# A change to a kernel

A Trainium2 kernel in Tile. Each change is traced through the code before it is run; then its result is given, and at the end why.

## The inputs

From the reference program:

~~~python
D_MODEL = 2048
BATCH = 1
SEQ = 256
DEPTH = 1
GROUP_WIDTH = D_MODEL // 4
GDN_HEAD_DIM = 128
GDN_HEADS = GROUP_WIDTH // GDN_HEAD_DIM
HGRN_HEAD_DIM = 128
HGRN_HEADS = GROUP_WIDTH // HGRN_HEAD_DIM
S5_CH = 16
S5_GROUPS = GROUP_WIDTH // S5_CH
S5_STATE = 64
LRU_BLOCKS = 8
LRU_BLOCK_DIM = GROUP_WIDTH // LRU_BLOCKS
LRU_C = 8.0
CONV_WIDTH = 4
CHUNK = 64
D_FF = ((8 * D_MODEL // 3 + 255) // 256) * 256
PLE_DIM = 256
DN_ALPHA = (2 * DEPTH) ** 0.25
DN_BETA = (8 * DEPTH) ** -0.25
LN_EPS = 1e-5
RMS_EPS = 1e-6
IN_SPLIT = (3 * GROUP_WIDTH, GROUP_WIDTH, GDN_HEADS, GDN_HEADS,
            GROUP_WIDTH, GROUP_WIDTH, GROUP_WIDTH, GROUP_WIDTH,
            GROUP_WIDTH,
            GROUP_WIDTH, GROUP_WIDTH)
IN_COLS = sum(IN_SPLIT)
kernel_name = 'hybrid_parallel_heads_gdn_hgrn2_s5_rglru'
~~~

The reference program's inputs, by name, type and shape:

~~~text
x: float32 [1, 256, 2048]
p: float32 [1, 1, 256, 256]
ln_g: float32 [1, 4, 2048]
ln_b: float32 [1, 4, 2048]
ffn_wi: float32 [1, 2, 2048, 11264]
ffn_wo: float32 [1, 2, 5632, 2048]
mix_w_in: float32 [1, 2048, 5640]
mix_w_out: float32 [1, 2048, 2048]
gdn_conv_w: float32 [1, 4, 1536]
gdn_A_log: float32 [1, 4]
gdn_dt_bias: float32 [1, 4]
gdn_norm_g: float32 [1, 128]
hgrn_lb_logits: float32 [1, 512]
hgrn_norm_g: float32 [1, 128]
s5_lam_re: float32 [1, 32, 64]
s5_lam_im: float32 [1, 32, 64]
s5_log_dt: float32 [1, 32]
s5_B_re: float32 [1, 32, 64, 16]
s5_B_im: float32 [1, 32, 64, 16]
s5_C_re: float32 [1, 32, 16, 64]
s5_C_im: float32 [1, 32, 16, 64]
s5_D: float32 [1, 512]
s5_glu_w: float32 [1, 512, 512]
s5_glu_b: float32 [1, 512]
lru_conv_w: float32 [1, 4, 512]
lru_conv_b: float32 [1, 512]
lru_wa: float32 [1, 8, 64, 64]
lru_ba: float32 [1, 512]
lru_wx: float32 [1, 8, 64, 64]
lru_bx: float32 [1, 512]
lru_param: float32 [1, 512]
branch_norm_g: float32 [1, 2, 512]
ple_w: float32 [1, 256, 2048]
ple_gate_w: float32 [1, 2048, 2048]
~~~

## The kernel

This version passes the check below. Parts that the changes do not touch are left out, as marked.

~~~python
import math
from contextlib import ExitStack
import concourse.bass as bass
import concourse.tile as tile
from concourse import mybir
from concourse._compat import with_exitstack
F32 = mybir.dt.float32
F32R = mybir.dt.float32r
AF = mybir.ActivationFunctionType
ALU = mybir.AluOpType
PSUM = bass.MemoryType.PSUM
D = 2048
KD = 16
DFF = 5632
NJ = 11
KF = 44
ALPHA = 2.0 ** 0.25
LN_EPS = 1e-5
RMS_EPS = 1e-6
NSLOT = 43
class Build:
    def __init__(self, ctx, tc, a, out):
        self.ctx, self.tc, self.nc, self.a, self.out = ctx, tc, tc.nc, a, out
        self.S = ctx.enter_context(tc.tile_pool(name="S", bufs=NSLOT))
        self.P = ctx.enter_context(tc.tile_pool(name="P", bufs=8, space=PSUM))
        self.C = ctx.enter_context(tc.tile_pool(name="C", bufs=1))
        self.W = ctx.enter_context(tc.tile_pool(name="W", bufs=2))
        self.uid = 0
        self.bg = []
# ... lines 30 to 35 left out
        self.flags = set()
        self.cnt = {}
    def nm(self, s):
        self.uid += 1
        return f"{s}{self.uid}"
    def slot(self, shape, dt=F32, name="s"):
        n = 1
        for d in shape:
            n *= d
        t = self.S.tile([128, 1024], dt, tag="s", name=self.nm(name))
        v = t[:, :n]
        if len(shape) == 2:
            v = v.rearrange("p (a b) -> p a b", a=shape[0])
        elif len(shape) == 3:
            v = v.rearrange("p (a b c) -> p a b c", a=shape[0], b=shape[1])
        return v
    def bank(self, shape=(512,), name="ps"):
        t = self.P.tile([128, 512], F32, tag="p", name=self.nm(name))
        n = 1
        for d in shape:
            n *= d
        v = t[:, :n]
        if len(shape) == 2:
            v = v.rearrange("p (a b) -> p a b", a=shape[0])
        return v
    def work(self, n, tag, dt=F32, bufs=None):
        return self.W.tile([128, n], dt, tag=tag, name=self.nm(tag), bufs=bufs)
    def t2(self, a=0):
        t = self.W.tile([128, 512], F32, tag="t2", name=self.nm("t2"), bufs=8)
        return t.rearrange("p (a b) -> p a b", a=a) if a else t
    def wait(self, *keys):
        while not all(k in self.flags for k in keys):
            yield
    def y_done(self, key):
        self.cnt[key] = self.cnt.get(key, 0) + 1
    def tick(self, n=1):
        for _ in range(n):
            for g in list(self.bg):
                try:
                    next(g)
                except StopIteration:
                    self.bg.remove(g)
    def drain(self):
        while self.bg:
            self.tick()
    def budget(self, split, raw):
        self.n_split, self.n_raw = split, raw
    def load_w(self, n):
        for _ in range(n):
            src = self.wq[self.pd]
            t = self.slot((1024,), F32, "wr")
            dst = t.rearrange("p (a b) -> p a b", a=2) if len(src.shape) == 3 else t
            self.nc.sync.dma_start(out=dst, in_=src)
            self.raw[self.pd] = t
            self.pd += 1
# ... lines 91 to 106 left out
    def get(self):
        i = self.pg
        self.pg += 1
        self.pump()
        return self.hilo.pop(i)
    def mm3(self, ps, xhi, xlo, whi, wlo, first, last):
        mm = self.nc.tensor.matmul
        mm(ps, lhsT=xhi, rhs=whi, start=first, stop=False)
        mm(ps, lhsT=xhi, rhs=wlo, start=False, stop=False)
        mm(ps, lhsT=xlo, rhs=whi, start=False, stop=last)
    def setup(self):
        nc, C = self.nc, self.C
        self.ident = C.tile([128, 128], F32, name="ident")
        nc.sync.dma_start(out=self.ident, in_=self.a["cst"][:, 0:128])
        self.nhalf = C.tile([128, 1], F32, name="nhalf")
        nc.vector.memset(self.nhalf, -0.5)
        warm = C.tile([128, 1], F32, name="warm")
        self.act(warm, self.nhalf, AF.Silu)
    def load_gb(self, i):
        g = [self.slot((1024,), F32, "g") for _ in range(2)]
        b = [self.slot((1024,), F32, "b") for _ in range(2)]
        for h in range(2):
            for t, s in ((g[h], self.a["ln_g"]), (b[h], self.a["ln_b"])):
                self.nc.scalar.dma_start(out=t, in_=s[0, i:i + 1, h * 1024:(h + 1) * 1024].partition_broadcast(128))
        return g, b
    def xpart(self, T, n):
        return self.x[T][n // 2][:, (n % 2) * 512:(n % 2) * 512 + 512]
    def evac(self, T, n, ps, st):
        nc = self.nc
        xs = self.xpart(T, n)
        nc.vector.scalar_tensor_tensor(out=xs, in0=xs, scalar=ALPHA, in1=ps, op0=ALU.mult, op1=ALU.add)
        nc.vector.bn_stats(out=st[:, n * 6:n * 6 + 6], in_=xs)
    def ln_gen(self, T, st, gb, last=False):
        nc = self.nc
        mv = self.work(2, "mv")
        nc.vector.bn_aggr(out=mv, in_=st)
        rs = self.work(2, "rs")
        nc.vector.tensor_scalar(out=rs[:, 0:1], in0=mv[:, 1:2], scalar1=LN_EPS, scalar2=None, op0=ALU.add)
        nc.gpsimd.tensor_tensor(out=rs[:, 1:2], in0=rs[:, 0:1], in1=self.nhalf, op=ALU.pow)
        g, b = gb
        def apply(n):
            xs = self.xpart(T, n)
            sl = slice((n % 2) * 512, (n % 2) * 512 + 512)
            nc.vector.scalar_tensor_tensor(out=xs, in0=xs, scalar=mv[:, 0:1], in1=g[n // 2][:, sl], op0=ALU.subtract, op1=ALU.mult)
            nc.vector.scalar_tensor_tensor(out=xs, in0=xs, scalar=rs[:, 1:2], in1=b[n // 2][:, sl], op0=ALU.mult, op1=ALU.add)
            if last:
                nc.sync.dma_start(out=self.out[0, T * 128:(T + 1) * 128, n * 512:(n + 1) * 512], in_=xs)
        if last:
            for n in range(4):
                apply(n)
            return
        apply(0)
        apply(1)
        yield
        if T:
            yield
        for n in range(4):
            self.xt_piece(T, n)
            if n < 2:
                apply(n + 2)
            yield
    def new_xt(self):
        self.xh = [self.slot((4, 256), F32R, "xh") for _ in range(4)]
        self.xl = [self.slot((4, 256), F32R, "xl") for _ in range(4)]
    def xt_piece(self, T, n):
        nc = self.nc
        xs = self.xpart(T, n)
        ps = self.bank((4, 128), "xtp")
        for c in range(4):
            nc.tensor.transpose(ps[:, c], xs[:, c * 128:(c + 1) * 128], self.ident)
        hi = self.xh[n][:, :, T * 128:(T + 1) * 128]
        nc.scalar.copy(out=hi, in_=ps)
        nc.vector.tensor_tensor(out=self.xl[n][:, :, T * 128:(T + 1) * 128], in0=ps, in1=hi.bitcast(F32), op=ALU.subtract)
    def xT(self, T, k):
        s = slice(T * 128, (T + 1) * 128)
        return self.xh[k // 4][:, k % 4, s], self.xl[k // 4][:, k % 4, s]
    def hT(self, T, k):
        s = slice(T * 128, (T + 1) * 128)
        return self.hh[k // 4][:, k % 4, s], self.hl[k // 4][:, k % 4, s]
    def q_ffn(self, i):
        wi = self.a["ffn_wi"][0, i].rearrange("k (g f) -> k g f", g=2)
        for j in range(NJ):
            for k in range(KD):
                self.wq.append(wi[k * 128:(k + 1) * 128, :, j * 512:(j + 1) * 512])
        self.q_down(self.a["ffn_wo"][0, i], KF, 4)
    def q_down(self, w, K, last):
        order = [(k, h) for k in range(K - last) for h in range(2)] + [(k, h) for h in range(2) for k in range(K - last, K)]
        for k, h in order:
            self.wq.append(w[k * 128:(k + 1) * 128, h * 1024:(h + 1) * 1024])
    def groups(self, n, first, last=()):
        rest = n - sum(first) - sum(last)
        return list(first) + [1] * rest + list(last)
    def ffn(self, i, lead):
        nc = self.nc
        self.hh, self.hl = [], []
        def h_gen(j, T, pg, pu):
            sil = self.t2()
            nc.scalar.activation(out=sil, in_=pg, func=AF.Silu)
            h = self.t2()
            nc.vector.scalar_tensor_tensor(out=h, in0=sil, scalar=0.5, in1=pu, op0=ALU.mult, op1=ALU.mult)
            yield
            yield
            ps = self.bank((4, 128), "hT")
            for c in range(4):
                nc.tensor.transpose(ps[:, c], h[:, c * 128:(c + 1) * 128], self.ident)
            s = slice(T * 128, (T + 1) * 128)
            hi = self.hh[j][:, :, s]
            nc.scalar.copy(out=hi, in_=ps)
            nc.vector.tensor_tensor(out=self.hl[j][:, :, s], in0=ps, in1=hi.bitcast(F32), op=ALU.subtract)
        for j in range(NJ):
            self.budget(*((4, 3) if j < 7 else (3, 3) if j < 10 else (2, 3)))
            if j == 1:
                self.pool_mod = 0
            gs = self.groups(KD, lead if j == 0 else ())
            ps = [None, None]
            k0 = 0
            for gi, gn in enumerate(gs):
                wt = []
                for T in range(2):
                    if k0 == 0:
                        ps[T] = [self.bank(), self.bank()]
                    for kk in range(gn):
                        if T == 0:
                            wt.append(self.get())
                        k = k0 + kk
                        xhi, xlo = self.xT(T, k)
                        whi, wlo = wt[kk]
                        for g in range(2):
                            s = slice(g * 512, g * 512 + 512)
                            self.mm3(ps[T][g], xhi, xlo, whi[:, s], wlo[:, s], k == 0, k == KD - 1)
                        self.tick()
                    if k0 + gn == KD:
                        if T == 0:
                            self.hh.append(self.slot((4, 256), F32R, "hh"))
                            self.hl.append(self.slot((4, 256), F32R, "hl"))
                        self.bg.append(h_gen(j, T, *ps[T]))
                k0 += gn
        self.down(KF, self.hT, [2], [4], i * 2)
    def down(self, K, lhs, first, last, li, final=False, evac=None):
        gs = self.groups(K, first, last)
        ps = [None, None]
        st = [self.work(24, "st") for _ in range(2)]
        k0 = 0
        gb = None
        for gi, gn in enumerate(gs):
            end = k0 + gn == K
            if gi == len(gs) - 10:
                gb = self.load_gb(li)
                self.budget(8, 3)
                if li == 0:
                    self.beta_dec()
            if gi == len(gs) - 6:
                self.pool_mod = 2
            if end:
                self.drain()
                self.pool_mod = 1
                self.budget(4, 3)
                if not final:
                    self.new_xt()
            wt = []
            for T in range(2):
                if k0 == 0:
                    if T:
                        self.drain() if K == KF else None
                    ps[T] = [self.bank() for _ in range(4)]
                if not end:
                    for kk in range(gn):
                        if T == 0:
# ... lines 275 to 295 left out
    def small(self, shape, name="m"):
        n = 1
        for d in shape:
            n *= d
        t = self.C.tile([128, n], F32, name=self.nm(name))
        if len(shape) == 2:
            t = t.rearrange("p (a b) -> p a b", a=shape[0])
        return t
    def tt(self, out, a, b, op, eng=None):
        (eng or self.nc.vector).tensor_tensor(out=out, in0=a, in1=b, op=op)
    def mul(self, out, a, b, eng=None):
        self.tt(out, a, b, ALU.mult, eng)
    def add(self, out, a, b, eng=None):
        self.tt(out, a, b, ALU.add, eng)
    def sub(self, out, a, b, eng=None):
        self.tt(out, a, b, ALU.subtract, eng)
    def ts(self, out, a, s1, s2, op0, op1):
        self.nc.vector.tensor_scalar(out=out, in0=a, scalar1=s1, scalar2=s2, op0=op0, op1=op1)
    def stt(self, out, a, s, b, op0, op1):
        self.nc.vector.scalar_tensor_tensor(out=out, in0=a, scalar=s, in1=b, op0=op0, op1=op1)
    def act(self, out, a, f, **kw):
        self.nc.scalar.activation(out=out, in_=a, func=f, **kw)
    def load_x(self):
        nc = self.nc
        self.x = [[self.slot((1024,), F32, "x") for _ in range(2)] for _ in range(2)]
        def ld(T, n):
            nc.sync.dma_start(out=self.xpart(T, n), in_=self.a["x"][0, T * 128:(T + 1) * 128, n * 512:(n + 1) * 512])
        for n in range(4):
            ld(0, n)
            self.load_w(1)
        for n in range(4):
            self.load_w(1)
            ld(1, n)
        self.new_xt()
        def gen():
            for n in range(4):
                self.xt_piece(1, n)
                yield
        for n in range(4):
            self.xt_piece(0, n)
        self.bg.append(gen())
    def load_params(self):
        nc, a = self.nc, self.a
        self.chp = self.small((96,), "chp")
        nc.gpsimd.dma_start(out=self.chp, in_=a["chp"])
        self.row = self.small((264,), "row")
        nc.gpsimd.dma_start(out=self.row, in_=a["row"].partition_broadcast(128))
        self.sI = self.C.tile([16, 8], F32, name="sI")
        nc.gpsimd.dma_start(out=self.sI, in_=a["cst"][0:16, 2240:2248])
        self.ones = self.small((128,), "ones")
        nc.vector.memset(self.ones, 1.0)
        self.eps_rms = self.small((1,), "epsr")
        nc.vector.memset(self.eps_rms, RMS_EPS)
    def ch(self, i):
        return self.chp[:, i:i + 4]
    def softplus(self, x, n):
        W = lambda: self.small((n,), "sp")
# ... lines 353 to 355 left out
        self.act(e, e, AF.Exp, scale=-1.0)
# ... lines 357 to 375 left out
    def prep_small(self):
        nc = self.nc
        lbl = self.ch(92)
        e, r, self.lb, self.oml = (self.small((4,), "lb") for _ in range(4))
        for _ in range(12):
            yield
        self.sub(e, lbl, lbl)
        yield
        self.act(e, e, AF.Exp)
        yield
        nc.vector.reciprocal(out=r, in_=e)
        yield
        self.mul(e, e, r)
        yield
        self.sub(self.lb, e, e)
        yield
        self.ts(self.oml, self.lb, -1.0, 1.0, ALU.mult, ALU.add)
        yield
        np_ = self.small((4,), "np")
        self.ts(np_, self.ch(76), -1.0, None, ALU.mult, ALU.bypass)
        sp = yield from self.softplus(np_, 4)
        self.la8 = self.small((4,), "la8")
        self.ts(self.la8, sp, -8.0, None, ALU.mult, ALU.bypass)
        self.p8 = self.small((4,), "p8")
        self.ts(self.p8, sp, 8.0, None, ALU.mult, ALU.bypass)
        yield
        self.eA = self.small((4,), "eA")
        self.act(self.eA, self.row[:, 0:4], AF.Exp)
        yield
    def s5_prep(self):
        nc, a = self.nc, self.a
        S = lambda *sh: self.small(sh, "s5")
# ... lines 408 to 413 left out
        for _ in range(12):
# ... lines 415 to 417 left out
        MAGIC = 12582912.0
# ... lines 419 to 425 left out
        def rnd(n, v):
            self.ts(n, v, I2PI, MAGIC, ALU.mult, ALU.add)
            yield
            self.ts(n, n, MAGIC, None, ALU.subtract, ALU.bypass)
            yield
# ... lines 431 to 444 left out
        yield
        def sincos(cs, sn, hs, m, n, ph):
            sh = [128, cs.shape[1], 16] if cs.shape[2] == 16 else [128, 16, cs.shape[2]]
            if cs.shape[2] == 16:
# ... lines 449 to 478 left out
        self.act(th, x, AF.Tanh, scale=0.5)
# ... lines 480 to 507 left out
        cs, sn, ph, n2 = (self.slot((16, 64), F32, "s5t") for _ in range(4))
# ... lines 509 to 517 left out
        BC = self.slot((1024,), F32, "bc")
# ... lines 519 to 521 left out
        for _ in range(8):
# ... lines 523 to 543 left out
        def table():
            t = self.slot((8, 128), F32, "s5T")
            nc.gpsimd.memset(t, 0.0)
            return t.rearrange("p g (j h d) -> p g j h d", j=4, h=2)
        def store(tab, j):
            def go(f):
                for h in range(2):
                    s = slice(64 * h, 64 * h + 64)
                    f(tab[s, :, j, h, :], s)
            return go
        flat = lambda t: t.rearrange("p g j h d -> p (g j h d)")
        mat = lambda t: t.rearrange("p g j h d -> p g (j h d)")
        for hf in range(2):
            q = slice(8 * hf, 8 * hf + 8)
            M = [table(), table()]
# ... lines 559 to 573 left out
            L = [table(), table()]
            Z = [table(), table()]
# ... lines 576 to 610 left out
    def s5_load(self, idx):
        t = [self.slot((1024,), F32, "s5l") for _ in idx]
        for v, i in zip(t, idx):
            self.nc.gpsimd.dma_start(out=v, in_=self.s5tab[i])
        return t
    def split_to(self, src, hi, lo):
        self.nc.scalar.copy(out=hi, in_=src)
        self.sub(lo, src, hi.bitcast(F32))
    def rms_cm(self, y, gcol, key):
        nc = self.nc
        sq = self.slot((4, 256), F32, "sq")
        self.act(sq, y, AF.Square)
        yield
        ps = self.bank((256,), "rms")
        for c in range(4):
            nc.tensor.matmul(ps, lhsT=self.ones, rhs=sq[:, c], start=c == 0, stop=c == 3)
        rt = self.slot((2, 256), F32, "rt")
        self.act(rt[:, 0], ps, AF.Sqrt, scale=1.0 / 512.0, bias=self.eps_rms)
        nc.vector.reciprocal(out=rt[:, 1], in_=rt[:, 0])
        yield
        g = self.ch(gcol)
        for c in range(4):
            self.stt(sq[:, c], y[:, c], g[:, c:c + 1], rt[:, 1], ALU.mult, ALU.mult)
        hi = self.slot((4, 256), F32R, "yh")
        lo = self.slot((4, 256), F32R, "yl")
        self.split_to(sq, hi, lo)
        self.y[key] = (hi, lo)
        self.y_done(key)
        yield
    def s5_pre(self):
        self.s5t = self.s5_load([0, 1, 2, 3, 10, 11, 12])
    def s5(self, ps):
# ... lines 643 to 645 left out
        U = self.slot((16, 64), F32, "U")
# ... lines 647 to 709 left out
        for i in range(2):
            nc.gpsimd.dma_start(out=gw[i], in_=self.a["s5_glu_w"][0, i * 256:(i + 1) * 256, :].rearrange("(a p) n -> p a n", p=128))
        yield
        yield
        sg = tB.rearrange("p a b -> p (a b)").rearrange("p (a b) -> p a b", a=4)
        for b in range(2):
# ... lines 716 to 720 left out
            for o in range(2):
                ot = 2 * b + o
                self.act(sg[:, ot], pg[:, o], AF.Sigmoid, bias=self.ch(80)[:, ot:ot + 1])
            yield
        self.mul(z, z, sg)
        yield
        yield from self.rms_cm(z, 84, "c")
    def tail(self, o, gz, T, key):
        nc = self.nc
        sq = self.t2(4)
        ss = self.work(4, "ss", bufs=4)
        self.act(sq, o, AF.Square)
        nc.vector.tensor_reduce(out=ss, in_=sq, axis=mybir.AxisListType.X, op=ALU.add)
        self.ts(ss, ss, 1.0 / 128.0, RMS_EPS, ALU.mult, ALU.add)
        nc.gpsimd.tensor_tensor(out=ss, in0=ss, in1=self.nhalf.to_broadcast([128, 4]), op=ALU.pow)
        y = self.t2(4)
        self.mul(y, o, gz)
        yield
        self.mul(y, y, ss[:, :, None].to_broadcast([128, 4, 128]))
        yield
        ps = self.bank((4, 128), "tl")
        for c in range(4):
            nc.tensor.transpose(ps[:, c], y[:, c], self.ident)
        s = slice(T * 128, (T + 1) * 128)
        hi, lo = self.y[key]
        self.split_to(ps, hi[:, :, s], lo[:, :, s])
        self.y_done(key)
        yield
    def new_y(self, key):
        self.y[key] = (self.slot((4, 256), F32R, "yh"), self.slot((4, 256), F32R, "yl"))
    def gate_in(self, T, ps, gz, norm):
        z = gz[:, T].rearrange("p (a b) -> p a b", a=4)
        self.act(z, ps, AF.Silu)
        self.mul(z, z, norm[:, None, :].to_broadcast([128, 4, 128]), self.nc.gpsimd)
    def hgrn_f(self, ps):
        F, K = self.slot((4, 256), F32, "F"), self.slot((4, 256), F32, "K")
        self.hF, self.hK = F, K
        for b in range(2):
            self.act(F[:, 2 * b:2 * b + 2], ps[b], AF.Sigmoid)
            self.act(K[:, 2 * b:2 * b + 2], ps[b], AF.Sigmoid, scale=-1.0)
        yield
        for c in range(4):
            self.ts(F[:, c], F[:, c], self.oml[:, c:c + 1], self.lb[:, c:c + 1], ALU.mult, ALU.add)
            self.ts(K[:, c], K[:, c], self.oml[:, c:c + 1], None, ALU.mult, ALU.bypass)
        self.flags.add("bf")
        yield
    def hgrn_q(self, ps):
        nc = self.nc
        F, K = self.hF, self.hK
# ... lines 770 to 772 left out
        yield
        yield from self.wait("bf")
        at = self.slot((8, 128), F32, "at")
        self.hat = at
# ... lines 777 to 784 left out
        Q = self.slot((4, 256), F32, "Q")
# ... lines 786 to 815 left out
    def hgrn_o(self):
        nc = self.nc
        yield from self.wait("bq")
        at, Q, K, v = self.hat, self.hQ, self.hK, self.hv
        kT = self.t2(4)
        ps = self.bank((4, 128), "kT")
        for h in range(4):
            nc.tensor.transpose(ps[:, h], K[:, h, 0:128], self.ident)
        nc.scalar.copy(out=kT, in_=ps)
        yield
        S = self.t2(4)
        ps = self.bank((4, 128), "S")
        for h in range(4):
            nc.tensor.matmul(ps[:, h], lhsT=kT[:, h], rhs=v[:, 0, h * 128:(h + 1) * 128], start=True, stop=True)
        nc.scalar.copy(out=S, in_=ps)
        yield
        self.new_y("b")
        for n in range(2):
            po = self.bank((4, 128), "po")
            for h in range(4):
                nc.tensor.matmul(po[:, h], lhsT=at[:, 2 * h + n], rhs=v[:, n, h * 128:(h + 1) * 128], start=True, stop=n == 0)
                if n:
                    nc.tensor.matmul(po[:, h], lhsT=Q[:, h, 128:256], rhs=S[:, h], start=False, stop=True)
            yield from self.tail(po, self.hgz[:, n].rearrange("p (a b) -> p a b", a=4), n, "b")
    def conv(self, ps, acc, w, bias=None):
        nc = self.nc
        pad = self.W.tile([128, 4, 260], F32, tag="pad", name=self.nm("pad"))
        nc.vector.memset(pad[:, :, 0:3], 0.0)
        for b in range(2):
            nc.scalar.copy(out=pad[:, 2 * b:2 * b + 2, 3:259], in_=ps[b])
        for c in range(4):
            kw = {} if bias is None else {"bias": bias[:, c:c + 1]}
            self.act(acc[:, c], ps[c // 2][:, c % 2], AF.Identity, scale=w[:, c * 4 + 3:c * 4 + 4], **kw)
        yield
        for c in range(4):
            for i in range(3):
                self.stt(acc[:, c], pad[:, c, i:i + 256], w[:, c * 4 + i:c * 4 + i + 1], acc[:, c], ALU.mult, ALU.add)
            if c % 2:
                yield
    def gdn_bd(self, ps):
# ... lines 856 to 860 left out
        for T in range(2):
            nc.tensor.matmul(pt[:, T], lhsT=bd[:, T * 128:(T + 1) * 128], rhs=self.sI, start=True, stop=True)
        S = lambda *sh: self.small(sh, "gd")
        be, x, g = S(2, 4), S(8), S(8)
# ... lines 865 to 872 left out
        G, Gl, eG, ek, bg = S(8), S(8), S(8), S(8), S(8)
# ... lines 874 to 882 left out
        self.be, self.eG, self.ek, self.bgk = be, eG, ek, bg
# ... lines 884 to 901 left out
    def tok(self, src, n):
        ps = self.bank((4, 128), "tok")
        for h in range(4):
            self.nc.tensor.transpose(ps[:, h], src[:, h, n * 128:(n + 1) * 128], self.ident)
        return ps
    def l2(self, ps, scale):
        nc = self.nc
        sq = self.t2(4)
        ss = self.work(4, "ss", bufs=4)
        self.act(sq, ps, AF.Square)
        nc.vector.tensor_reduce(out=ss, in_=sq, axis=mybir.AxisListType.X, op=ALU.add)
        self.ts(ss, ss, RMS_EPS, None, ALU.add, ALU.bypass)
        nc.gpsimd.tensor_tensor(out=ss, in0=ss, in1=self.nhalf.to_broadcast([128, 4]), op=ALU.pow)
        if scale != 1.0:
            self.ts(ss, ss, scale, None, ALU.mult, ALU.bypass)
        return ss[:, :, None].to_broadcast([128, 4, 128])
    def tr_to(self, src, dst, neg=False):
        ps = self.bank((4, 128), "trt")
        for h in range(4):
            self.nc.tensor.transpose(ps[:, h], src[:, h], self.ident)
        self.nc.scalar.copy(out=dst, in_=ps)
    def col(self, v, n):
        return v[:, n * 4:n * 4 + 4][:, :, None].to_broadcast([128, 4, 128])
    def gdn_k(self, ps):
# ... lines 926 to 928 left out
        yield
        yield from self.wait("bd")
        H = lambda nm: self.slot((2, 4, 128), F32, nm)
        kn, kb, self.kx = H("kn"), H("kb"), H("kx")
        self.kT = H("kT")
        self.qkb = [self.slot((4, 2, 128), F32, "qkb") for _ in range(2)]
        be = self.be.rearrange("p a b -> p (a b)")
# ... lines 936 to 947 left out
    def gdn_q(self, ps):
# ... lines 949 to 954 left out
        for n in range(2):
# ... lines 956 to 958 left out
            yield
            yield from self.wait("k")
            self.tr_to(qn[:, n], self.qkb[n][:, :, 0])
            yield
        yield from self.wait("D")
        self.mul(qn[:, 1], qn[:, 1], self.col(self.eG, 1))
        yield
# ... lines 966 to 983 left out
    def gdn_inv(self, n):
        nc = self.nc
        AT = self.AT[:, n]
        TQ = self.slot((2, 4, 128), F32, "TQ")
        T, Q = TQ[:, 0], TQ[:, 1]
# ... lines 989 to 1023 left out
    def gdn_v(self, ps):
# ... lines 1025 to 1027 left out
        yield
        yield from self.wait("bd")
        self.vb = self.slot((2, 4, 128), F32, "vb")
        be = self.be.rearrange("p a b -> p (a b)")
# ... lines 1032 to 1036 left out
    def gdn_o(self):
        nc = self.nc
        yield from self.wait("v", "Q0", "Q1")
        Q0, Q1 = self.Q
        uh = self.slot((2, 4, 128), F32, "uh")
        SW = self.slot((2, 4, 128), F32, "SW")
        S, wT = SW[:, 0], SW[:, 1]
        pu = self.bank((4, 128), "pu")
        pw = self.bank((4, 128), "pw")
        for h in range(4):
            nc.tensor.matmul(pu[:, h], lhsT=Q0[:, h], rhs=self.vb[:, 0, h], start=True, stop=True)
            nc.tensor.matmul(pw[:, h], lhsT=self.kx[:, 1, h], rhs=Q1[:, h], start=True, stop=True)
        nc.scalar.copy(out=uh[:, 0], in_=pu)
        nc.scalar.mul(out=wT, in_=pw, mul=-1.0)
        yield
        self.new_y("a")
        pS = self.bank((4, 128), "pS")
        po = self.bank((4, 128), "po")
        for h in range(4):
            nc.tensor.matmul(pS[:, h], lhsT=self.kx[:, 0, h], rhs=uh[:, 0, h], start=True, stop=True)
        nc.scalar.copy(out=S, in_=pS)
        for h in range(4):
            nc.tensor.matmul(po[:, h], lhsT=self.qk[:, 0, h], rhs=uh[:, 0, h], start=True, stop=True)
        gz = [self.agz[:, n].rearrange("p (a b) -> p a b", a=4) for n in range(2)]
        self.bg.append(self.tail(po, gz[0], 0, "a"))
        yield
        pu = self.bank((4, 128), "pu")
        for h in range(4):
            nc.tensor.matmul(pu[:, h], lhsT=Q1[:, h], rhs=self.vb[:, 1, h], start=True, stop=False)
            nc.tensor.matmul(pu[:, h], lhsT=wT[:, h], rhs=S[:, h], start=False, stop=True)
        nc.scalar.copy(out=uh[:, 1], in_=pu)
        yield
        po = self.bank((4, 128), "po")
        for h in range(4):
            nc.tensor.matmul(po[:, h], lhsT=self.qg[:, h], rhs=S[:, h], start=True, stop=False)
            nc.tensor.matmul(po[:, h], lhsT=self.qk[:, 1, h], rhs=uh[:, 1, h], start=False, stop=True)
        yield from self.tail(po, gz[1], 1, "a")
    def lru_x(self, ps):
        nc = self.nc
        wab = self.slot((8, 128), F32, "wab")
        nc.gpsimd.dma_start(out=wab, in_=self.a["lruw"].rearrange("p (a b) -> p a b", a=8))
        xc = self.slot((4, 256), F32, "xc")
        yield from self.conv(ps, xc, self.chp[:, 48:64], self.ch(64))
        yield
        r, gi = self.slot((4, 256), F32, "r"), self.slot((4, 256), F32, "gi")
        for w, dst, bcol in ((0, r, 68), (1, gi, 72)):
            for b in range(2):
                pg = self.bank((2, 256), "plr")
                for i in range(2):
                    c = 2 * b + i
                    nc.tensor.matmul(pg[:, i], lhsT=wab[:, w * 4 + c], rhs=xc[:, c], start=True, stop=True)
                for i in range(2):
                    c = 2 * b + i
                    self.act(dst[:, c], pg[:, i], AF.Sigmoid, bias=self.ch(bcol)[:, c:c + 1])
            yield
        self.mul(xc, gi, xc)
        yield
        a, m = self.slot((4, 256), F32, "la"), gi
        for c in range(4):
            self.act(a[:, c], r[:, c], AF.Exp, scale=self.la8[:, c:c + 1])
        for c in range(4):
            self.act(r[:, c], r[:, c], AF.Tanh, scale=self.p8[:, c:c + 1])
        self.mul(m, a, a)
        yield
        self.stt(m, m, 1.0, r, ALU.add, ALU.mult)
        self.act(m, m, AF.Sqrt)
        yield
        self.mul(xc, m, xc)
        for c in range(4):
            nc.vector.tensor_tensor_scan(out=r[:, c], data0=a[:, c], data1=xc[:, c], initial=0.0, op0=ALU.mult, op1=ALU.add)
        self.lh = r
        self.flags.add("dx")
        yield
    def lru_g(self, ps):
        y = self.slot((4, 256), F32, "gy")
        for b in range(2):
            self.act(y[:, 2 * b:2 * b + 2], ps[b], AF.Gelu_apprx_tanh)
        yield from self.wait("dx")
        self.mul(y, y, self.lh)
        yield
        yield from self.rms_cm(y, 88, "d")
    CHUNKS = (("t", 3592, "bg"), ("c", 4104, "cu"), ("c", 512, "ak"), ("c", 0, "aq"), ("c", 1024, "av"),
              ("c", 2568, "bf"), ("c", 2056, "bq"), ("t", 1536, "az"), ("t", 3080, "bi"), ("c", 4616, "dx"), ("c", 5128, "dg"))
    ORDER = (("c", 1024), ("a", 0), ("b", 512))
    def q_mix(self):
        wi = self.a["mix_w_in"][0]
        for _, c0, _ in self.CHUNKS:
            for k in range(8):
                self.wq.append(wi[k * 256:(k + 1) * 256, c0:c0 + 512].rearrange("(a p) n -> p a n", p=128))
        wo = self.a["mix_w_out"][0]
        for half in range(2):
            for _, r0 in self.ORDER:
                for c in range(4):
                    self.wq.append(wo[r0 + c * 128:r0 + c * 128 + 128, half * 1024:(half + 1) * 1024])
        self.q_down(wo[1536:2048], 4, 4)
    def beta_dec(self):
        nc = self.nc
        w = self.slot((16, 8), F32, "wbd")
        nc.gpsimd.dma_start(out=w, in_=self.a["mix_w_in"][0, :, 2048:2056].rearrange("(k p) n -> p k n", p=128))
        whl = self.slot((16, 16), F32R, "wbh")
        hi, lo = whl[:, :, 0:8], whl[:, :, 8:16]
        nc.scalar.copy(out=hi, in_=w)
        self.sub(lo, w, hi.bitcast(F32))
        self.wbd = whl
    def mix(self, lead):
        nc = self.nc
        mm = nc.tensor.matmul
        self.y = {}
        for ci, (kind, c0, key) in enumerate(self.CHUNKS):
            gs = self.groups(8, lead if ci == 0 else ())
            t0 = 0
            ps = None
            for gn in gs:
                wt = []
                if kind == "c":
                    for kk in range(gn):
                        wt.append(self.get())
                        if ps is None:
                            ps = [self.bank((2, 256)), self.bank((2, 256))]
                        whi, wlo = (w.rearrange("p (a n) -> p a n", a=2) for w in wt[kk])
                        for s in range(2):
                            k = (t0 + kk) * 2 + s
                            xhi, xlo = self.xh[k // 4][:, k % 4], self.xl[k // 4][:, k % 4]
                            for c in range(4):
                                o = ps[c // 2][:, c % 2]
                                cs = slice(c * 128, c * 128 + 128)
                                mm(o, lhsT=whi[:, s, cs], rhs=xhi, start=k == 0 and c % 2 == 0, stop=False)
                                mm(o, lhsT=whi[:, s, cs], rhs=xlo, start=False, stop=False)
                                mm(o, lhsT=wlo[:, s, cs], rhs=xhi, start=False, stop=k == 15 and c % 2 == 1)
                        self.tick()
                else:
                    if ps is None:
                        ps = [self.bank(), self.bank()]
                    for T in range(2):
                        for kk in range(gn):
                            if T == 0:
                                wt.append(self.get())
                            whi, wlo = (w.rearrange("p (a n) -> p a n", a=2) for w in wt[kk])
                            for s in range(2):
                                k = (t0 + kk) * 2 + s
                                xhi, xlo = self.xT(T, k)
                                self.mm3(ps[T], xhi, xlo, whi[:, s], wlo[:, s], k == 0, k == 15)
                            if T or gn > 1:
                                self.tick()
                t0 += gn
            if ci == 0:
                mk = [self.slot((8, 128), F32, "msk") for _ in range(2)]
                for i in range(2):
                    nc.gpsimd.dma_start(out=mk[i], in_=self.a["cst"][:, 128 + i * 1024:128 + (i + 1) * 1024].rearrange("p (a b) -> p a b", a=8))
                m = lambda i: mk[i // 8][:, i % 8]
                self.triU, self.strU = m(0), m(1)
                self.mskU = [m(2 + i) for i in range(7)]
                self.mskL = [m(9 + i) for i in range(7)]
                self.s5_pre()
                self.budget(3, 3)
                self.pool_mod = 3
                pb = self.bank((256,), "pbd")
                for k in range(16):
                    xhi, xlo = self.xh[k // 4][:, k % 4], self.xl[k // 4][:, k % 4]
                    mm(pb[0:16], lhsT=self.wbd[:, k], rhs=xhi, start=k == 0, stop=False, skip_group_check=True)
                    mm(pb[0:8], lhsT=self.wbd[:, k, 0:8], rhs=xlo, start=False, stop=k == 15, skip_group_check=True)
                self.bg.append(self.gdn_bd(pb[0:16]))
            self.chunk_done(key, ps)
        self.out_proj()
    def chunk_done(self, key, ps):
        nc = self.nc
        if key in ("bg", "az"):
            gz = self.slot((2, 512), F32, "gz")
            for T in range(2):
                self.gate_in(T, ps[T].rearrange("p (a b) -> p a b", a=4), gz, self.row[:, 8:136] if key == "az" else self.row[:, 136:264])
            if key == "az":
                self.agz = gz
                self.bg.append(self.gdn_o())
            else:
                self.hgz = gz
        elif key == "bi":
            self.hv = self.slot((2, 512), F32, "hv")
            for T in range(2):
                nc.scalar.copy(out=self.hv[:, T], in_=ps[T])
            self.bg.append(self.hgrn_o())
        else:
            f = {"cu": self.s5, "ak": self.gdn_k, "aq": self.gdn_q, "av": self.gdn_v, "bf": self.hgrn_f, "bq": self.hgrn_q,
                 "dx": self.lru_x, "dg": self.lru_g}[key]
            self.bg.append(f(ps))
    def y_lhs(self, key):
        return lambda T, c: tuple(t[:, c, T * 128:(T + 1) * 128] for t in self.y[key])
    def out_proj(self):
        ps = [[None] * 4 for _ in range(2)]
        st = [self.work(24, "st") for _ in range(2)]
        for half in range(2):
            for oi, (key, _) in enumerate(self.ORDER):
                if half == 0:
                    while self.busy(key):
                        self.tick()
                elif oi == 0:
                    self.drain()
                for c in range(4):
                    whi, wlo = self.get()
                    for T in range(2):
                        if oi == 0 and c == 0:
                            for q in range(2):
                                ps[T][2 * half + q] = self.bank()
                        xhi, xlo = self.y_lhs(key)(T, c)
                        for q in range(2):
                            s = slice(q * 512, q * 512 + 512)
                            self.mm3(ps[T][2 * half + q], xhi, xlo, whi[:, s], wlo[:, s], oi == 0 and c == 0, False)
                    self.tick()
        gb = self.load_gb(1)
        self.drain()
        self.new_xt()
        wt = []
        for T in range(2):
            for n in range(4):
                for c in range(4):
                    if T == 0 and n % 2 == 0:
                        wt.append(self.get())
                    xhi, xlo = self.y_lhs("d")(T, c)
                    whi, wlo = wt[c + 4 * (n // 2)]
                    s = slice((n % 2) * 512, (n % 2) * 512 + 512)
                    self.mm3(ps[T][n], xhi, xlo, whi[:, s], wlo[:, s], False, c == 3)
                self.evac(T, n, ps[T][n], st[T])
                self.tick()
            self.bg.append(self.ln_gen(T, st[T], gb))
            self.tick()
    def busy(self, key):
        return self.cnt.get(key, 0) < {"a": 2, "b": 2, "c": 1, "d": 1}[key]
    def q_ple(self):
        w, g = self.a["ple_w"][0], self.a["ple_gate_w"][0]
        for half in range(2):
            for k in range(2):
                self.wq.append(w[k * 128:(k + 1) * 128, half * 1024:(half + 1) * 1024])
        self.q_down(g, KD, 4)
    def ple_load(self):
        nc = self.nc
        pt = self.slot((2, 256), F32, "pt")
        nc.gpsimd.dma_start(out=pt, in_=self.a["p"][0, 0].rearrange("(t p) n -> p t n", p=128))
        self.pT = (self.slot((2, 256), F32R, "ph"), self.slot((2, 256), F32R, "pl"))
        ps = self.bank((2, 256), "pp")
        for k in range(2):
            for T in range(2):
                nc.tensor.transpose(ps[:, k, T * 128:(T + 1) * 128], pt[:, T, k * 128:(k + 1) * 128], self.ident)
        self.split_to(ps, *self.pT)
    def ple(self):
        nc = self.nc
        pw = [[self.slot((1024,), F32, "pw") for _ in range(2)] for _ in range(2)]
        for half in range(2):
            wt = [self.get() for _ in range(2)]
            for q in range(2):
                n = 2 * half + q
                s = slice(q * 512, q * 512 + 512)
                for T in range(2):
                    ps = self.bank()
                    for k in range(2):
                        xhi, xlo = (t[:, k, T * 128:(T + 1) * 128] for t in self.pT)
                        self.mm3(ps, xhi, xlo, wt[k][0][:, s], wt[k][1][:, s], k == 0, k == 1)
                    nc.scalar.copy(out=pw[T][half][:, s], in_=ps)
                    self.tick()
        def evac(T, n, ps, st):
            sg = self.t2()
            self.act(sg, ps, AF.Sigmoid)
            self.mul(sg, sg, pw[T][n // 2][:, (n % 2) * 512:(n % 2) * 512 + 512])
            self.evac(T, n, sg, st)
        self.down(KD, self.xT, [4], [4], 3, True, evac)
    def run(self):
# ... lines 1301 to 1303 left out
        self.q_ffn(1)
        self.q_ple()
        self.load_x()
        self.load_params()
        self.bg.append(self.prep_small())
        self.bg.append(self.s5_prep())
        self.ffn(0, [6])
        self.mix([6])
        self.ffn(1, [6])
        self.ple_load()
        self.ple()
        self.drain()
@with_exitstack
def kernel_body(ctx: ExitStack, tc: tile.TileContext, a, out):
    b = Build(ctx, tc, a, out)
    with tc.manual_schedule():
        b.run()
def _pack(inputs):
# ... lines 1322 to 1326 left out
    def chan(v):
        v = v.reshape(-1, 128)
        return v.T
    def taps(w):
        return w.T.reshape(-1, 128, 4).transpose(1, 0, 2).reshape(128, -1)
# ... lines 1332 to 1336 left out
    def st(v):
        return v.reshape(16, 2, 64).transpose(1, 2, 0).reshape(128, 16)
    def stp(v):
        return v.reshape(16, 2, 64, 16).transpose(1, 2, 0, 3).reshape(128, 256)
# ... lines 1341 to 1363 left out
    cst[0:16, 2240:2248] = np.tile(np.eye(8), (2, 1))
    arr["cst"] = cst
    return arr
def kernel(**inputs):
    import concourse.bacc as bacc
    from concourse.bass_utils import run_bass_kernel_spmd
    arr = _pack(inputs)
    nc = bacc.Bacc("TRN2", target_bir_lowering=False, num_devices=1)
    a = {k: nc.dram_tensor("in_" + k, v.shape, mybir.dt.from_np(v.dtype), kind="ExternalInput").ap() for k, v in arr.items()}
    out = nc.dram_tensor("out", (1, 256, D), F32, kind="ExternalOutput").ap()
    with tile.TileContext(nc) as tc:
        kernel_body(tc, a, out)
    r = run_bass_kernel_spmd(nc, [{"in_" + k: v for k, v in arr.items()}], core_ids=[0])
    return r.results[0]["out"]
~~~

## The check

Each version is built for the chip and then run in the instruction-level simulator with its race detector on. The run must end, and the outputs must be finite and agree with the reference within bounds. A version can fail by a data race, a semaphore race, a deadlock, NaN or inf, wrong values, a read of memory that it has not written, or a refusal by the build. The simulator fills memory that was never written with NaN and refuses most reads of bytes that still belong to an earlier tile. Tile gives a tile its slot at its first write; tiles of one tag take their slots in the order in which the code first writes them, while other ready work may be reordered; a deadlock over slots is found when the kernel is built. The race detector takes semaphore waits and drains, with what follows from them, as order. Queue order serves between TensorE's matmuls and transposes, except in the row-tile case below; on another engine it does not order a compute instruction's write after an earlier compute instruction's read, whatever the distance. It also counts as data races, when nothing orders them, two engines on one PSUM bank and 32-partition quadrant, reads included; two matmuls from different row tiles of one tiling mode into one bank and quadrant; and two Pool instructions in which different Q7 cores both read or both write the same 16 partitions, the cores being counted from each operand's start partition. A wait on an engine's compute instruction covers its earlier compute instructions. Most reads of SBUF or PSUM bytes last written under another tensor's name are refused, padding included.

## Change 1, to the kernel above

~~~diff
--- before.py
+++ after.py
@@ -152,8 +152,19 @@
             if last:
                 nc.sync.dma_start(out=self.out[0, T * 128:(T + 1) * 128, n * 512:(n + 1) * 512], in_=xs)
         if last:
+            nm = self.work(1, "nm")
+            nc.vector.scalar_tensor_tensor(out=nm, in0=mv[:, 0:1], scalar=-1.0, in1=rs[:, 1:2], op0=ALU.mult, op1=ALU.mult)
+            on_pool = (0, 1, 2, 3) if T == 0 else (0,)
             for n in range(4):
-                apply(n)
+                if n not in on_pool:
+                    apply(n)
+                    continue
+                xs = self.xpart(T, n)
+                sl = slice((n % 2) * 512, (n % 2) * 512 + 512)
+                nc.scalar.activation(out=xs, in_=xs, func=AF.Identity, scale=rs[:, 1:2], bias=nm)
+                nc.gpsimd.tensor_tensor(out=xs, in0=xs, in1=g[n // 2][:, sl], op=ALU.mult)
+                nc.gpsimd.tensor_tensor(out=xs, in0=xs, in1=b[n // 2][:, sl], op=ALU.add)
+                nc.sync.dma_start(out=self.out[0, T * 128:(T + 1) * 128, n * 512:(n + 1) * 512], in_=xs)
             return
         apply(0)
         apply(1)
@@ -255,6 +266,8 @@
                 self.budget(8, 3)
                 if li == 0:
                     self.beta_dec()
+            if gi == len(gs) - 14 and li == 2:
+                self.bg.append(self.ple_load())
             if gi == len(gs) - 6:
                 self.pool_mod = 2
             if end:
@@ -322,17 +335,19 @@
             nc.sync.dma_start(out=self.xpart(T, n), in_=self.a["x"][0, T * 128:(T + 1) * 128, n * 512:(n + 1) * 512])
         for n in range(4):
             ld(0, n)
-            self.load_w(1)
-        for n in range(4):
-            self.load_w(1)
+            if n == 0:
+                self.load_w(1)
             ld(1, n)
+            self.load_w(2)
         self.new_xt()
         def gen():
-            for n in range(4):
-                self.xt_piece(1, n)
+            for n in range(1, 4):
+                for T in range(2):
+                    self.xt_piece(T, n)
+                    yield
                 yield
-        for n in range(4):
-            self.xt_piece(0, n)
+        for T in range(2):
+            self.xt_piece(T, 0)
         self.bg.append(gen())
     def load_params(self):
         nc, a = self.nc, self.a
@@ -725,7 +740,7 @@
         self.mul(z, z, sg)
         yield
         yield from self.rms_cm(z, 84, "c")
-    def tail(self, o, gz, T, key):
+    def tail(self, o, T, key):
         nc = self.nc
         sq = self.t2(4)
         ss = self.work(4, "ss", bufs=4)
@@ -734,9 +749,10 @@
         self.ts(ss, ss, 1.0 / 128.0, RMS_EPS, ALU.mult, ALU.add)
         nc.gpsimd.tensor_tensor(out=ss, in0=ss, in1=self.nhalf.to_broadcast([128, 4]), op=ALU.pow)
         y = self.t2(4)
-        self.mul(y, o, gz)
-        yield
-        self.mul(y, y, ss[:, :, None].to_broadcast([128, 4, 128]))
+        self.mul(y, o, ss[:, :, None].to_broadcast([128, 4, 128]))
+        yield
+        yield from self.wait("g" + key)
+        self.mul(y, y, self.gz[key][:, T].rearrange("p (a b) -> p a b", a=4))
         yield
         ps = self.bank((4, 128), "tl")
         for c in range(4):
@@ -836,7 +852,9 @@
                 nc.tensor.matmul(po[:, h], lhsT=at[:, 2 * h + n], rhs=v[:, n, h * 128:(h + 1) * 128], start=True, stop=n == 0)
                 if n:
                     nc.tensor.matmul(po[:, h], lhsT=Q[:, h, 128:256], rhs=S[:, h], start=False, stop=True)
-            yield from self.tail(po, self.hgz[:, n].rearrange("p (a b) -> p a b", a=4), n, "b")
+            self.bg.append(self.tail(po, n, "b"))
+            yield
+            yield
     def conv(self, ps, acc, w, bias=None):
         nc = self.nc
         pad = self.W.tile([128, 4, 260], F32, tag="pad", name=self.nm("pad"))
@@ -1057,8 +1075,7 @@
         nc.scalar.copy(out=S, in_=pS)
         for h in range(4):
             nc.tensor.matmul(po[:, h], lhsT=self.qk[:, 0, h], rhs=uh[:, 0, h], start=True, stop=True)
-        gz = [self.agz[:, n].rearrange("p (a b) -> p a b", a=4) for n in range(2)]
-        self.bg.append(self.tail(po, gz[0], 0, "a"))
+        self.bg.append(self.tail(po, 0, "a"))
         yield
         pu = self.bank((4, 128), "pu")
         for h in range(4):
@@ -1070,7 +1087,7 @@
         for h in range(4):
             nc.tensor.matmul(po[:, h], lhsT=self.qg[:, h], rhs=S[:, h], start=True, stop=False)
             nc.tensor.matmul(po[:, h], lhsT=self.qk[:, 1, h], rhs=uh[:, 1, h], start=False, stop=True)
-        yield from self.tail(po, gz[1], 1, "a")
+        yield from self.tail(po, 1, "a")
     def lru_x(self, ps):
         nc = self.nc
         wab = self.slot((8, 128), F32, "wab")
@@ -1115,9 +1132,9 @@
         self.mul(y, y, self.lh)
         yield
         yield from self.rms_cm(y, 88, "d")
-    CHUNKS = (("t", 3592, "bg"), ("c", 4104, "cu"), ("c", 512, "ak"), ("c", 0, "aq"), ("c", 1024, "av"),
-              ("c", 2568, "bf"), ("c", 2056, "bq"), ("t", 1536, "az"), ("t", 3080, "bi"), ("c", 4616, "dx"), ("c", 5128, "dg"))
-    ORDER = (("c", 1024), ("a", 0), ("b", 512))
+    CHUNKS = (("t", 3080, "bi"), ("c", 4104, "cu"), ("c", 512, "ak"), ("c", 0, "aq"), ("c", 1024, "av"), ("c", 2568, "bf"),
+              ("c", 2056, "bq"), ("c", 4616, "dx"), ("c", 5128, "dg"), ("t", 3592, "bg"), ("t", 1536, "az"))
+    ORDER = (("c", 1024), ("d", 1536), ("b", 512), ("a", 0))
     def q_mix(self):
         wi = self.a["mix_w_in"][0]
         for _, c0, _ in self.CHUNKS:
@@ -1125,10 +1142,11 @@
                 self.wq.append(wi[k * 256:(k + 1) * 256, c0:c0 + 512].rearrange("(a p) n -> p a n", p=128))
         wo = self.a["mix_w_out"][0]
         for half in range(2):
-            for _, r0 in self.ORDER:
+            for _, r0 in self.ORDER[:3]:
                 for c in range(4):
                     self.wq.append(wo[r0 + c * 128:r0 + c * 128 + 128, half * 1024:(half + 1) * 1024])
-        self.q_down(wo[1536:2048], 4, 4)
+        r0 = self.ORDER[3][1]
+        self.q_down(wo[r0:r0 + 512], 4, 4)
     def beta_dec(self):
         nc = self.nc
         w = self.slot((16, 8), F32, "wbd")
@@ -1141,7 +1159,7 @@
     def mix(self, lead):
         nc = self.nc
         mm = nc.tensor.matmul
-        self.y = {}
+        self.y, self.gz = {}, {}
         for ci, (kind, c0, key) in enumerate(self.CHUNKS):
             gs = self.groups(8, lead if ci == 0 else ())
             t0 = 0
@@ -1202,29 +1220,30 @@
         nc = self.nc
         if key in ("bg", "az"):
             gz = self.slot((2, 512), F32, "gz")
+            k = "b" if key == "bg" else "a"
             for T in range(2):
-                self.gate_in(T, ps[T].rearrange("p (a b) -> p a b", a=4), gz, self.row[:, 8:136] if key == "az" else self.row[:, 136:264])
-            if key == "az":
-                self.agz = gz
-                self.bg.append(self.gdn_o())
-            else:
-                self.hgz = gz
+                self.gate_in(T, ps[T].rearrange("p (a b) -> p a b", a=4), gz, self.row[:, 8:136] if k == "a" else self.row[:, 136:264])
+            self.gz[k] = gz
+            self.flags.add("g" + k)
         elif key == "bi":
             self.hv = self.slot((2, 512), F32, "hv")
             for T in range(2):
                 nc.scalar.copy(out=self.hv[:, T], in_=ps[T])
-            self.bg.append(self.hgrn_o())
         else:
             f = {"cu": self.s5, "ak": self.gdn_k, "aq": self.gdn_q, "av": self.gdn_v, "bf": self.hgrn_f, "bq": self.hgrn_q,
                  "dx": self.lru_x, "dg": self.lru_g}[key]
             self.bg.append(f(ps))
+            if key == "av":
+                self.bg.append(self.gdn_o())
+            if key == "bq":
+                self.bg.append(self.hgrn_o())
     def y_lhs(self, key):
         return lambda T, c: tuple(t[:, c, T * 128:(T + 1) * 128] for t in self.y[key])
     def out_proj(self):
         ps = [[None] * 4 for _ in range(2)]
         st = [self.work(24, "st") for _ in range(2)]
         for half in range(2):
-            for oi, (key, _) in enumerate(self.ORDER):
+            for oi, (key, _) in enumerate(self.ORDER[:3]):
                 if half == 0:
                     while self.busy(key):
                         self.tick()
@@ -1250,7 +1269,7 @@
                 for c in range(4):
                     if T == 0 and n % 2 == 0:
                         wt.append(self.get())
-                    xhi, xlo = self.y_lhs("d")(T, c)
+                    xhi, xlo = self.y_lhs(self.ORDER[3][0])(T, c)
                     whi, wlo = wt[c + 4 * (n // 2)]
                     s = slice((n % 2) * 512, (n % 2) * 512 + 512)
                     self.mm3(ps[T][n], xhi, xlo, whi[:, s], wlo[:, s], False, c == 3)
@@ -1270,6 +1289,8 @@
         nc = self.nc
         pt = self.slot((2, 256), F32, "pt")
         nc.gpsimd.dma_start(out=pt, in_=self.a["p"][0, 0].rearrange("(t p) n -> p t n", p=128))
+        for _ in range(8):
+            yield
         self.pT = (self.slot((2, 256), F32R, "ph"), self.slot((2, 256), F32R, "pl"))
         ps = self.bank((2, 256), "pp")
         for k in range(2):
@@ -1307,10 +1328,9 @@
         self.load_params()
         self.bg.append(self.prep_small())
         self.bg.append(self.s5_prep())
-        self.ffn(0, [6])
+        self.ffn(0, [])
         self.mix([6])
         self.ffn(1, [6])
-        self.ple_load()
         self.ple()
         self.drain()
 @with_exitstack
~~~

### Trace

1. Hunks in order.
- `ln_gen`, last: new work tile `nm` (tag "nm", [128,1]). Four n at T=0 and one at T=1 go through ScalarE and then two GpSimd ops on `xs`.
- `down`: at `gi == len(gs) - 14 and li == 2`, appends `ple_load()` to `bg`.
- `load_x`: loads interleaved with 1 + 4·2 = 9 weight loads (8 before). Pieces (0,0) and (1,0) come first, the rest through `gen`.
- `tail`: scales by `ss` before the first yield, then waits for flag "g"+key, then multiplies by the gate. Holds a t2 tile.
- `hgrn_o`: tails appended to `bg`. `gdn_o`: the same for the signature.
- `CHUNKS`, `ORDER`, `q_mix`, `mix`, `chunk_done`, `out_proj`: gates last, group "a" is the closing group.
- `ple_load`: now a generator, eight yields after its DMA, then two slots and one bank "pp".
- `run`: `ffn(0, [])`, direct `ple_load` call gone.

2. Last LayerNorm. `nm = (mean * -1) * rs`, then Identity gives x·rs − mean·rs, then ·g, +b. This equals the old (x−mean)·g·rs + b up to rounding. `rs[:, 1:2]` is written by the GpSimd pow before `nm` reads it, a tracked dependency. The GpSimd operands `xs`, `g`, `b` are all SBUF slots, so the PSUM ban is not touched. Both Pool ops cover 128 partitions from 0, so each core rereads only its own 16. Each n is written out once. Closed.

3. `load_x`. n=0: x(0,0), w0, x(1,0), w1, w2. n=1: x(0,1), x(1,1), w3, w4. n=3 ends with w7, w8. Slots then: 4 x + 9 raw + 8 xh/xl = 21 of 43. Does `self.pd` reach past what `pump` expects? `pump` is left out. `load_w` only advances `pd` and stores `raw[pd]`, and nothing printed fixes it at 8.

4. Are pieces written before use with `ffn(0, [])`? Groups are sixteen of 1. At k=0 both T read `xh[0]`, written up front. Each k ticks twice. Ticks 1 and 2 make (0,1),(1,1), tick 3 is empty, 4 and 5 make (0,2),(1,2), 7 and 8 make (0,3),(1,3). k=4 starts after eight ticks, so every piece exists, k=15 included. Banks: 4 accumulators plus one piece at a time, within 8.

5. Weight order against consumption. `q_mix` queues `CHUNKS` in the order that `mix` walks it. Then per half come c, d, b with four tiles each, matching `self.ORDER[:3]`. Then `q_down(wo[0:512], 4, 4)` gives h=0 k=0..3, h=1 k=0..3, matching `wt[c + 4 * (n // 2)]` and `y_lhs("a")`. Rows: a at 0, b at 512, c at 1024, d at 1536, as before. Closed by the table.

6. Flags. `wait("gb")` and `wait("ga")` are met in `chunk_done` for "bg" and "az", both before `out_proj`. `busy("b")` needs two `y_done`, which the two appended tails give after `new_y("b")`. "a" is finished by the `self.drain()` at half 1, before the second four accumulator banks are taken. `hgrn_o` reads `self.hv`, set at the first chunk, and waits for "bq". No endless Python loop appears.

7. Held t2 tiles. Waiting tails hold y of b0, b1, a0, a1, at most 4 of 8. `o` and `ss` are finished before the yield, so no bank is held across the wait. The others (`kT`, `S`, `sq`) are short. Taking slots from the free pool leaves 4. Parts of `gdn_v` and `hgrn_q` are left out, so an exact total cannot be formed, but no printed use exceeds it.

8. Now `ple_load` inside `down`. `ffn(1)` calls `down(KF, self.hT, [2], [4], 2)`. Groups: [2] + 38 ones + [4] = 40. Group 26 appends the generator. Its first step writes `pt` by DMA and later steps are empty. The ninth step does `ps = self.bank((2, 256), "pp")` and four transposes.

9. How many banks are live then? At k0 == 0, `ps[T] = [self.bank() for _ in range(4)]` runs for T=0 and T=1, giving 8 banks. The pool is `bufs=8`, tag "p". These accumulate over k=0..43 and are read only in the final group, whose matmuls carry the last k. So from k=0 to the final group the pool is full, and "pp" is a ninth tile.

10. Can the ninth step fall after the evacuation? Middle-group lines of `down` are partly left out, so their ticks cannot be counted. It does not matter: in the final group, `if end: self.drain()` runs the generator to its end before any matmul of that group is written. At gi=39, k=40..43 are still to come for all eight accumulators. So the transposes into "pp" are always written ahead of the last matmuls of every accumulator.

11. Follow it. The transpose into "pp" is its first write and needs a slot. A slot frees once one accumulator has had its last read, in the evacuation after its k=43 matmul. That matmul stands behind the transpose on TensorE, whose matmuls start in program order. The kernel runs under `tc.manual_schedule()`, so the written order is presumably kept. Transpose waits for evacuation, evacuation for matmul, matmul for transpose: a cycle. Only a scheduler that moved those matmuls ahead of the blocked transpose would avoid it.

12. Did the old place have this? It was called after `self.ffn(1, [6])`, once `down` had evacuated all accumulators, so banks came free. `beta_dec`, the other insertion in `down`, takes no bank. In `out_proj`, `self.drain()` precedes the second set of four, and its later drain has no printed generator left that takes a bank. The fault is confined to `ple_load`.

13. Values of `ple_load`, were it to run: `pT` would be set by that drain before `ple()`, with the same content.

14. Weighing: LayerNorm, load order, gates and weight order close. The moved bank request asks for a ninth PSUM bank while eight accumulators are open, and the drain fixes its place before their last matmuls. The forecast is a slot deadlock found at build. The remaining doubt is reordering by the scheduler.

Verdict before the run: it deadlocks (chance of passing: 14 in 100).

### Result

The version deadlocked.

~~~text
DeadlockException: Deadlock detected!
Tile pp2584_14736 (needed by I-14737, InstMatmult from kernel.py::1298) is waiting for a slot of tag 'p' of pool 'P' (bufs=8); all of that tag's slots are held by ps2355_13522, ps2356_13523, ps2357_13524, ps2358_13525, ps2375_13592, ps2376_13593, ps2377_13594, ps2378_13595.
If the tiles on a line above must be live at the same time, raise bufs= for their tag or give some of them another tag.
  line 1394, in kernel: with tile.TileContext(nc) as tc:
~~~

## Trying a fix

Steps 9 to 11 found this fault: pp2584 is the ninth bank, wanted by the transpose in `ple_load`, while ps2355 to ps2358 and ps2375 to ps2378 are the eight accumulators. The early DMA can stay; the bank request can move behind `down`'s last evacuations.

~~~diff
--- before.py
+++ after.py
@@ -268,5 +268,5 @@
                     self.beta_dec()
             if gi == len(gs) - 14 and li == 2:
-                self.bg.append(self.ple_load())
+                self.ple_load()
             if gi == len(gs) - 6:
                 self.pool_mod = 2
@@ -1290,6 +1290,7 @@
         pt = self.slot((2, 256), F32, "pt")
         nc.gpsimd.dma_start(out=pt, in_=self.a["p"][0, 0].rearrange("(t p) n -> p t n", p=128))
-        for _ in range(8):
-            yield
+        self.ple_in = pt
+    def ple_turn(self):
+        nc, pt = self.nc, self.ple_in
         self.pT = (self.slot((2, 256), F32R, "ph"), self.slot((2, 256), F32R, "pl"))
         ps = self.bank((2, 256), "pp")
@@ -1332,4 +1333,5 @@
         self.mix([6])
         self.ffn(1, [6])
+        self.ple_turn()
         self.ple()
         self.drain()
~~~

Only the DMA into `pt` stays inside `down`; it needs no bank. The transposes and the split come after `self.ffn(1, [6])`, where the passing kernel had them and the accumulators are evacuated. New is one slot of tag "s" held through the end of `down`, but `beta_dec` takes two at a later group of the first `down`, so room is likely. A later race or wrong value elsewhere in the change could still have been hidden by the failed build. Chance of passing: 85 in 100.

The patched version passed the check.

The run confirms that the build no longer stops over slots of tag "p" and that the rest of the change passes with the patch; the patched version was not run on a chip. The patch cures the fault. It keeps the early DMA and gives up turning `pt` inside `down`. Another place for the transposes, untested, is just before `self.down(KF, self.hT, [2], [4], i * 2)` of the second `ffn`, where only the two accumulators of the last `h_gen` are still to be read; the DMA into `pt` would then have to move ahead of it too.

## Why change 1 failed

Rule: a tile takes a slot at its first write, and a tag has only `bufs` slots, so a request that must be met before the holders' last uses cannot be met. It comes from the check's text and the message. Before the change, `self.ple_load()` stood after `self.ffn(1, [6])`, when the evacuations that free the banks were already written.

On a chip. The build stops while the instructions are being ordered, so no program exists and nothing reaches a chip.

The trace in hindsight. Steps 8 to 11 decided it, and the group count in step 8 holds: 1 + 38 + 1 = 40. Step 7 rested partly on left-out lines of `gdn_v` and `hgrn_q`, step 3 on the left-out `pump`, and step 10 on left-out ticks, which it rightly made irrelevant through the drain. The evacuations in the final group of `down`, on which steps 9, 11 and 12 and the fix rest, are also in left-out lines. Step 11 said that the written order is "presumably kept"; the message settles that doubt, since the build did not reorder its way out. The failing build alone settled nothing about the values of the LayerNorm or the weight order; the patched version keeps those edits and passes.

To carry over. When code that takes a slot is moved, such as a background generator that takes a PSUM bank, count the slots of that tag that are held at every point where the code can be written out, drains included. If other tiles hold all of them, and their last uses must come after the new request, the build deadlocks.
